# A change to a kernel

A Trainium2 kernel in raw Bass. Each change is traced through the code before it is run; then its result is given, and at the end why.

## The inputs

From the reference program:

~~~python
D_MODEL = 1024
BATCH = 1
SEQ = 512
DEPTH = 2
CHUNK = 64
Q_BLOCK = 128
EPS = 1e-6
SSD_HEAD_DIM = 64
SSD_WIDTH = D_MODEL // 2
SSD_HEADS = SSD_WIDTH // SSD_HEAD_DIM
SSD_GROUPS = 2
SSD_STATE = 64
CONV_WIDTH = 4
XBC_WIDTH = SSD_WIDTH + 2 * SSD_GROUPS * SSD_STATE
POOL_WINDOWS = (2, 4, 8, 16)
POOL_GROUPS = len(POOL_WINDOWS)
POOL_WIDTH = D_MODEL // 4
POOL_GROUP_DIM = POOL_WIDTH // POOL_GROUPS
SB_HEAD_DIM = 64
SB_WIDTH = D_MODEL // 4
SB_HEADS = SB_WIDTH // SB_HEAD_DIM
MIX_WIDTH = SSD_WIDTH + POOL_WIDTH + SB_WIDTH
IN_WIDTH = SSD_WIDTH + XBC_WIDTH + SSD_HEADS + POOL_WIDTH + 3 * SB_WIDTH
PEER_HEADS = 8
PEER_TOPK = 16
N_KEYS = 128
N_EXPERTS = N_KEYS * N_KEYS
PEER_QDIM = 256
PEER_HALF = PEER_QDIM // 2
PEER_BLOCK = 128
kernel_name = "hybrid_ssd_pool_stickbreak_peer"
_drawn_inputs = setup_inputs
def setup_inputs(seed: int = 0):
    key = jax.random.key(seed)
    ks = jax.random.split(key, 22)
    L, D = DEPTH, D_MODEL
    f32 = jnp.float32
    nrm = jax.random.normal
    dt0 = jnp.exp(jax.random.uniform(ks[9], (L, SSD_HEADS), f32,
                                     float(np.log(1e-3)), float(np.log(1e-1))))
    return {
        'x': nrm(ks[0], (BATCH, SEQ, D), f32),
        'c': nrm(ks[1], (BATCH, D), f32),
        'ada_w': nrm(ks[2], (L, D, 6 * D), f32) * (0.5 * D ** -0.5),
        'ada_b': nrm(ks[3], (L, 6 * D), f32) * 0.01,
        'mix_norm_g': 1.0 + 0.05 * nrm(ks[4], (L, D), f32),
        'ffn_norm_g': 1.0 + 0.05 * nrm(ks[5], (L, D), f32),
        'w_in': nrm(ks[6], (L, D, IN_WIDTH), f32) * D ** -0.5,
        'conv_w': nrm(ks[7], (L, CONV_WIDTH, XBC_WIDTH), f32) * CONV_WIDTH ** -0.5,
        'conv_b': nrm(ks[8], (L, XBC_WIDTH), f32) * 0.01,
        'dt_bias': dt0 + jnp.log(-jnp.expm1(-dt0)),
        'a_log': jnp.log(jax.random.uniform(ks[10], (L, SSD_HEADS), f32, 1.0, 16.0)),
        'd_skip': 1.0 + 0.05 * nrm(ks[11], (L, SSD_HEADS), f32),
        'ssd_norm_g': 1.0 + 0.05 * nrm(ks[12], (L, SSD_WIDTH), f32),
        'pool_w': nrm(ks[13], (L, POOL_GROUPS, POOL_GROUP_DIM, POOL_GROUP_DIM), f32) * POOL_GROUP_DIM ** -0.5,
        'pool_scale': 1.0 + 0.1 * nrm(ks[14], (L, POOL_WIDTH), f32),
        'w_out': nrm(ks[15], (L, MIX_WIDTH, D), f32) * MIX_WIDTH ** -0.5,
        'peer_wq': nrm(ks[16], (L, D, PEER_HEADS * PEER_QDIM), f32) * D ** -0.5,
        'peer_keys': nrm(ks[17], (L, PEER_HEADS, 2, N_KEYS, PEER_HALF), f32) * PEER_HALF ** -0.5,
        'peer_u': nrm(ks[18], (L, N_EXPERTS, D), f32) * D ** -0.5,
        'peer_v': nrm(ks[19], (L, N_EXPERTS, D), f32),
        'final_norm_g': 1.0 + 0.05 * nrm(ks[20], (D,), f32),
    }
def setup_inputs(seed=0):
    import zlib
    import numpy as np
    out = dict(_drawn_inputs(seed))
    spreads = {}
    factors = {'conv_b': 3.489}
    for name, (base, spread) in spreads.items():
        noise = np.random.default_rng([zlib.crc32(name.encode()), seed]).standard_normal(out[name].shape)
        drawn = base * np.exp(spread * noise) if base else spread * noise
        out[name] = jnp.asarray(drawn.astype(out[name].dtype))
    for name, factor in factors.items():
        out[name] = (out[name] * factor).astype(out[name].dtype)
    return out
~~~

## The kernel

This version passes the check below. Parts that the changes do not touch are left out, as marked.

~~~python
from contextlib import ExitStack
import concourse.bass as bass
from concourse import mybir
F32 = mybir.dt.float32
F32R = mybir.dt.float32r
U32 = mybir.dt.uint32
ALU = mybir.AluOpType
ACT = mybir.ActivationFunctionType
AX = mybir.AxisListType
P = 128
LAYERS = 2
D = 1024
KT = D // P
T = 512
NT = T // P
EPS = 1e-6
HEADS = 8
# ... lines 18 to 25 left out
N_Q = 16
N_KEYS = 128
OUT0 = N_IN
WQ0 = OUT0 + N_OUT
U0 = WQ0 + N_Q
# ... lines 31 to 34 left out
PAD = 16
PJW = PAD + T
ADA_SETS = 3
ADA_COLS = 2 * D
ADA_GROUPS = ADA_COLS // T
# ... lines 40 to 42 left out
FIRST_ADA = (0, 2, 1, 4, 3, 6, 5, 7)
assert sorted(FIRST_ADA) == list(range(KT))
SEGS = 16
PH = 8
# ... lines 47 to 94 stand in the diff
          ("w_dt", KT * HEADS), ("pool_w", 2 * P)]
PCOL = {}
_c = 0
for _n, _w in PARAMS:
    PCOL[_n] = (_c, _w)
# ... lines 100 to 104 left out
assert [c for n in range(N_Q - 1) for c in chunks_of(n)] == list(range(GAP_ADA, ADA_CHUNKS))
# ... lines 106 to 112 left out
class Steps:
    def __init__(self, eng, sem, settled=None):
        self.eng, self.sem, self.settled, self.n = eng, sem, settled, 0
    def settle(self):
        self.eng.sem_inc(self.settled, 1)
    def mark(self, ins):
        ins.then_inc(self.sem, 1)
        self.n += 1
        return self.n
    def link(self, ins):
        ins.then_inc(self.sem, 1)
        self.n += 1
        self.eng.wait_ge(self.sem, self.n)
def build(nc, xT, cT, final_g, adaw, wst, params, keysT, u_0, u_1, v_0, v_1, g_dram, a_dram, outT):
    u_rows, v_rows = (u_0, u_1), (v_0, v_1)
    ctx = ExitStack()
    with ctx:
        def sb(name, shape, dt=F32, where=ctx):
            return where.enter_context(nc.sbuf_tensor(name, shape, dt))
        def sem(name):
            return ctx.enter_context(nc.semaphore(name))
        ident = sb("ident", [P, P])
        tri_le = sb("tri_le", [P, P])
        tri_ge = sb("tri_ge", [P, P])
# ... lines 137 to 143 stand in the diff
        par = sb("par", [P, NPAR])
# ... lines 145 to 150 stand in the diff
        w_hi = [sb(f"w_hi{s}", [P, KT, P], F32R) for s in range(2)]
        w_lo = [sb(f"w_lo{s}", [P, KT, P], F32R) for s in range(2)]
# ... lines 153 to 184 left out
        h32 = sb("h32", [P, KT, T], where=mixer)
# ... lines 186 to 217 left out
        mixer.close()
        mixed = h32
        router = ExitStack()
        sb("r_pad", [P, N_IN * PJW], where=router)
        sb("r_h32", [P, KT * T], where=router)
        sb("r_nrm", [P, 4 * T], where=router)
# ... lines 224 to 235 stand in the diff
        gcoef = sb("gcoef", [P, UG], where=router)
        router.close()
        r2 = ExitStack()
        i16 = sb("i16", [P, 2, NT, TOPK], U32, where=r2)
        sc2 = sb("sc2", [P, NT, N_KEYS], where=r2)
        cand = sb("cand", [P, PH, TOPK * TOPK], where=r2)
# ... lines 242 to 245 left out
        pick = sb("pick", [P, HK, TOPK], where=r2)
        route = sb("route", [P, 3, HK], where=r2)
        gsum = sb("gsum", [P, 2, PH], where=r2)
        r2.close()
        r3 = ExitStack()
        oneh = [sb(f"oneh{s}", [P, 2, QUAD, P], where=r3) for s in range(2)]
        stage = [sb(f"stage{s}", [P, N_KEYS, GCHUNK], where=r3) for s in range(2)]
# ... lines 253 to 266 stand in the diff
        ada_buf = sb("ada_buf", [P, ADA_SLOTS, ADA_COLS], where=late)
        sb("to_rows", [P, 29728 - 29056], where=late)
        ada_row = [sb(f"ada_row{s}", [P, T], where=late) for s in range(2)]
        late.close()
        def row_place(n):
            return h32[:, 5 + n, :] if n in (1, 2) else ada_row[n % 2][:, :]
        before_att = ExitStack()
        sb("to_zs", [P, 28192], where=before_att)
        pooled = sb("pooled", [P, 2, T], where=before_att)
        dt_part = pooled[:, 0, :]
        before_att.close()
        bank = [ctx.enter_context(nc.psum_tensor(f"bank{i}", [P, T], F32)) for i in range(8)]
# ... lines 279 to 309 left out
        s_dve = sem("dve_steps")
# ... lines 311 to 371 left out
        s_rt = sem("route_ready")
        s_rtt = sem("route_transposed")
        s_idx = sem("route_rows_ready")
        s_oh = sem("one_hots_ready")
        s_gh = sem("gated_one_hots_ready")
        s_hsh = sem("gather_rhs_shifted")
# ... lines 378 to 383 stand in the diff
        s_gm = sem("gate_matrices_done")
        s_gv = sem("gate_matrices_taken")
        s_gst = [sem(f"gates_stored{s}") for s in range(2)]
        s_gin = [sem(f"gates_in{s}") for s in range(2)]
        s_ast = [sem(f"act_stored{s}") for s in range(2)]
        s_ain = [sem(f"act_in{s}") for s in range(2)]
        s_cp = sem("coef_product_ready")
# ... lines 391 to 405 left out
        def _(sp):
            sp.dma_start(cond[:, :], cT).then_inc(s_cin, 16)
            for h in range(2):
                half = slice(h * KT // 2, (h + 1) * KT // 2)
                sp.dma_start(x[:, half, :], xT[:, half, :]).then_inc(s_in[h], 16)
# ... lines 411 to 419 left out
            def load_acts(l, g):
                s = g % 2
                if g >= 2:
                    sp.wait_ge(s_cp, l * N_KEYS + (g - 1) * GROUP)
                for q in range(2):
                    sp.wait_ge(s_ast[q], (l * GROUPS + g + 1) * 16)
# ... lines 426 to 432 left out
            sp.dma_start(par[:, :], params[0]).then_inc(s_par, 16)
            for k in (1, 3, 5):
                sp.dma_start(ada_place(k), adaw[0, k]).then_inc(s_ada0[k], 16)
            load_w(0, 0)
            sp.dma_start(ada_place(7), adaw[0, 7]).then_inc(s_ada0[7], 16)
            load_w(0, 1)
            load_w(0, 2)
            sp.dma_start(fin_g[:, :], final_g).then_inc(s_fgin, 16)
            for l in range(LAYERS):
                for n in range(0 if l > 0 else RAWS, STREAM):
                    if l > 0 and n == RAWS:
                        sp.wait_ge(s_gate, l + 1)
                        sp.dma_start(par[:, :], params[l]).then_inc(s_par, 16)
                    if n == OUT0 + 5:
                        sp.wait_ge(s_ymix, l + 1)
# ... lines 448 to 454 stand in the diff
                    if n == U0 + GATE1 + 12:
                        load_acts(l, 1)
                    if n == U0 + GATE1 + 14:
                        load_gates(l, 1)
                    if EV0 + 6 <= n < STREAM - 2 and (n - EV0 + 2) % GROUP == 0:
# ... lines 460 to 464 left out
            for k in range(KT):
                sp.wait_ge(s_fin, k + 1)
                sp.dma_start(outT[:, k, :], x[:, k, :]).then_inc(s_ret, 16)
            sp.wait_ge(s_ret, KT * 16)
        @block.gpsimd
        def _(pool):
# ... lines 471 to 473 left out
            pool.memset(ident[:, :], 0.0).then_inc(s_const, 1)
            pool.memset(tri_le[:, :], 1.0).then_inc(s_const, 1)
            pool.memset(tri_ge[:, :], 1.0).then_inc(s_const, 1)
# ... lines 477 to 483 stand in the diff
                               base=0, pattern=[[-1, P]], channel_multiplier=1).then_inc(s_const, 1)
            pool.affine_select(out=tri_le[:, :], in_=tri_le[:, :], compare_op=ALU.is_ge, fill=0.0,
                               base=0, pattern=[[1, P]], channel_multiplier=-1).then_inc(s_const, 1)
            pool.affine_select(out=tri_ge[:, :], in_=tri_ge[:, :], compare_op=ALU.is_ge, fill=0.0,
                               base=0, pattern=[[-1, P]], channel_multiplier=1).then_inc(s_const, 1)
            pool.affine_select(out=tri_lt[:, :], in_=tri_lt[:, :], compare_op=ALU.is_gt, fill=0.0,
                               base=0, pattern=[[1, P]], channel_multiplier=-1).then_inc(s_const, 1)
# ... lines 491 to 509 left out
                                   ALU.subtract).then_inc(s_wl, 1)
            def gather(l, k):
# ... lines 512 to 517 stand in the diff
                    in_offset=bass.IndirectOffsetOnAxis(ap=gidx[:, k % UG:k % UG + 1], axis=0)
                ).then_inc(s_g[n % RING], 16)
# ... lines 520 to 537 left out
        def _(act):
# ... lines 539 to 574 left out
            for l in range(LAYERS):
# ... lines 576 to 695 left out
                for n in range(N_Q):
# ... lines 697 to 699 left out
                    nc.scalar.activation(qT[:, s, :], bank[s][:, :], ACT.Copy).then_inc(s_taken, 1)
# ... lines 701 to 706 left out
                for n in range(N_KEYS):
                    for q in quads_of(n):
                        act.wait_ge(s_oh, l * QUADS + q + 1)
                        for t in range(QUAD):
                            oh = oneh[q % OH_SLOTS][:, 1, t, :]
                            ins = nc.scalar.activation(oh, oh, ACT.Copy, scale=idxT[:, 2, q * QUAD + t:q * QUAD + t + 1])
                        ins.then_inc(s_gh, 1)
# ... lines 714 to 717 left out
                    nc.scalar.activation(act_out[:, p % 2, n % 2, :], bank[n % 2][:, 0:TD], ACT.Gelu).then_inc(s_taken, 1)
                    if n == 1:
# ... lines 720 to 741 stand in the diff
                        e = slice(part * STORE_KEYS, (part + 1) * STORE_KEYS)
                        act.wait_ge(s_gv, l * QUADS + (c + 1) * CHUNK_QUADS + 2)
                        act.dma_start(g_dram[c][:, e, :].rearrange("p e t -> p (e t)"),
                                      stage[c % 2][:, e, :].rearrange("p e t -> p (e t)")).then_inc(s_gst[c % 2], 16)
                    if n >= N_KEYS - 2:
                        b = n - (N_KEYS - 2)
                        act.wait_ge(s_cp, l * N_KEYS + b + 1)
                        nc.scalar.activation(c_hi[:, b, :], coef[:, b, :], ACT.Copy).then_inc(s_chi, 1)
                act.wait_ge(s_gd, l * GATHERS + UG)
                nc.scalar.activation(gcoef[:, :], gact[:, :], ACT.Gelu).then_inc(s_ga, 1)
                for b in range(N_KEYS):
                    if b + 2 < N_KEYS:
                        act.wait_ge(s_cp, l * N_KEYS + b + 3)
                        nc.scalar.activation(c_hi[:, (b + 2) % GROUP, :], coef[:, b % 2, :], ACT.Copy).then_inc(s_chi, 1)
# ... lines 756 to 764 left out
        def _(pe):
            mm = nc.tensor.matmul
# ... lines 767 to 806 left out
            for l in range(LAYERS):
# ... lines 808 to 1109 left out
                def u_tile(n, s):
                    project(l, U0 + n, s, tokens=slice(TG, T))
                def route_rows(tt):
                    pe.wait_ge(s_rt, l * (NT - 1) + tt)
# ... lines 1114 to 1119 stand in the diff
                if l == 0:
                    modulation(1, 1, 4)
                    modulation(1, 2, 4)
                else:
# ... lines 1124 to 1130 stand in the diff
                        u_tile(i * 2 + j, j)
# ... lines 1132 to 1146 stand in the diff
                            pe.wait_ge(s_gh, l * QUADS + u + 1 + i * per)
                            pe.wait_ge(s_gv, l * QUADS + u + 1 + i * per)
                            for t in range(QUAD):
# ... lines 1150 to 1155 stand in the diff
                def v_block(b, j, first=False, final=False):
                    pe.wait_ge(s_wh, l * STREAM + b + (EV0 + 1))
                    pe.wait_ge(s_wl, l * STREAM + b + (EV0 + 1))
                    pe.wait_ge(s_coef, l * N_KEYS + b + 1)
                    for k in (2, 3, 4, 5, 6, 7, 0, 1) if first else range(KT):
                        if first and k < 2:
                            pe.wait_ge(s_taken, l * TAKEN + TAKEN + 1 + k)
                        for w, c in ((w_hi, c_hi), (w_hi, c_lo), (w_lo, c_hi)):
                            last = mm(bank[k][:, TG:T], w[j % 2][:, k, :], c[:, j, :],
                                      start=(first and w is w_hi and c is c_hi), stop=(final and w is w_lo))
# ... lines 1166 to 1172 stand in the diff
                pe.wait_ge(s_gv, l * QUADS + QUADS + 2)
                if l == 0:
                    pe.wait_ge(s_modr, 1)
                for j in range(GROUP):
                    v_block(j, j, first=(j == 0))
# ... lines 1178 to 1186 left out
        def _(dve):
# ... lines 1188 to 1207 left out
            def modulated(l, which):
# ... lines 1209 to 1213 left out
                for k in range(KT):
                    dve.wait_ge(s_hh, l * HI_PARTS + (which * (KT + 4) + k + 1))
                    v.scalar_tensor_tensor(hL[:, k, :], h32[:, k, :], mod[:, 3 * which, k:k + 1],
                                           hH[:, k, :].bitcast(F32), ALU.add, ALU.subtract).then_inc(s_rhs, 1)
# ... lines 1218 to 1220 left out
            for j, p0, w in ((0, 0, 2), (0, 64, 4), (1, 0, 8), (1, 64, 16)):
                ins = v.tensor_scalar(inv_count[p0:p0 + 64, j, :], inv_count[p0:p0 + 64, j, :], float(w), None, ALU.min)
            ins.then_inc(s_const, 1)
            dve.wait_ge(s_const, 12)
# ... lines 1225 to 1230 stand in the diff
            for l in range(LAYERS):
                dve.wait_ge(s_par, (l + 1) * 16)
                v.memset(pj[:, 0:CONVS, 0:PAD], 0.0)
                v.memset(pj[:, XP0:XP0 + 2, 0:PAD], 0.0)
# ... lines 1235 to 1241 left out
                sums = bank[4] if l == 0 else mod_raw
# ... lines 1243 to 1249 left out
                for k in range(KT):
                    ins = v.tensor_scalar(h32[:, k, :], h32[:, k, :], mod[:, 0, k:k + 1], None, ALU.add)
                ins.then_inc(s_h32, 1)
                q = lambda n: tiny[:, n, :]
                def conv(j):
                    dve.wait_ge(s_taken, l * TAKEN + (XS0 + j + 3))
                    src = lambda w: pj[:, XS0 + j, PAD - 3 + w:PJW - 3 + w]
# ... lines 1257 to 1325 left out
                def scan_matrix(tt):
# ... lines 1327 to 1330 left out
                    for g in range(2):
                        dve.wait_ge(s_exp, l * 8 + tt * 2 + g + 1)
                        v.tensor_tensor(smat[:, g, :].rearrange("p (h c) -> p h c", h=4),
                                        seg[:, g, :].rearrange("p (h c) -> p h c", h=4),
                                        cbm[:, g, tt, :].unsqueeze(1).broadcast_to([P, 4, P]), ALU.mult).then_inc(s_sm, 1)
                def scan_taken(tt):
                    dve.wait_ge(s_y, l * NT + tt + 1)
                    if tt < NT - 1:
                        for g in range(2):
# ... lines 1340 to 1342 left out
                            if tt == 0:
                                ins = v.tensor_copy(st, gain)
                            else:
                                total = tiny[r, 13, tt * HEADS + 4 * g:tt * HEADS + 4 * g + 4].unsqueeze(2).broadcast_to([64, 4, HD])
                                link(v.tensor_tensor(st, st, total, ALU.mult))
                                ins = v.tensor_tensor(st, st, gain, ALU.add)
                            if g == 1:
                                ins.then_inc(s_st, 1)
                    if tt == 0:
                        v.tensor_copy(y_tok[:, tt, :], bank[3][:, :]).then_inc(s_yv, 1)
                    else:
                        for g in range(2):
                            c = slice(g * 256, (g + 1) * 256)
                            ins = v.tensor_tensor(heads(y_tok[:, tt, c]), heads(bank[4 + g][:, c]),
                                                  by_head(9, tt)[:, 4 * g:4 * g + 4, :], ALU.mult)
                        link(ins)
                        v.tensor_tensor(y_tok[:, tt, :], y_tok[:, tt, :], bank[3][:, :], ALU.add).then_inc(s_yv, 1)
                def zs_from(h, places, rows):
                    for i in rows:
# ... lines 1362 to 1367 stand in the diff
                    if n == 5:
                        time_step_log()
# ... lines 1370 to 1385 left out
                    if n == 13:
                        dve.wait_ge(s_pm, l + 1)
                        for j in range(2):
                            ins = v.tensor_scalar(mixed[:, 4 + j, :], bank[2 + 4 * j][:, :], pcol("pool_scale")[:, j:j + 1], None, ALU.mult)
                        ins.then_inc(s_pmv, 1)
# ... lines 1391 to 1406 left out
                    if n == 9:
                        dve.wait_ge(s_taken, l * TAKEN + (XP0 + 1 + 3))
                        link(v.tensor_tensor(pool_a[:, :, 1:], xp[:, :, 1:], xp[:, :, :PJW - 1], ALU.add))
# ... lines 1410 to 1421 stand in the diff
                    dve.wait_ge(s_yt, l * 4 + j + 1)
                    v.scalar_tensor_tensor(xbc[:, j, :], xbc[:, j, :], pcol("d_skip")[:, j:j + 1],
                                           bank[Y_BANK[j]][:, :], ALU.mult, ALU.add).then_inc(s_ydv, 1)
                dve.wait_ge(s_zsi, l + 1)
                dve.wait_ge(s_ydv, l * 4 + 4)
                for j in range(4):
                    v.tensor_tensor(xbc[:, j, :], xbc[:, j, :], pj[:, Z0 + j, PAD:PJW], ALU.mult).then_inc(s_ygv, 1)
# ... lines 1429 to 1432 left out
                def att_keep(h):
# ... lines 1434 to 1436 left out
                    for i in range(NT):
                        ins = v.tensor_tensor(lk[:, O4[i]:O4[i] + P], lk[:, O4[i]:O4[i] + P], tri_lt[:, :], ALU.mult)
                    ins.then_inc(s_nlk, 1)
                def att_arg(h):
                    w = arg[h % 2]
                    dve.wait_ge(s_cum, l * 4 + h + 1)
                    for i in range(NT):
                        b, o = ATT_BANK[h % 2][i]
                        ins = v.tensor_tensor(w[:, O4[i]:O4[i] + W4[i]], zs[h][:, O4[i]:O4[i] + W4[i]],
                                              bank[b][:, o:o + W4[i]], ALU.subtract)
                    link(ins)
                    for i in range(NT):
                        ins = v.tensor_scalar(w[:, O4[i]:O4[i] + P], w[:, O4[i]:O4[i] + P], 0.0, None, ALU.min)
                    ins.then_inc(s_arg, 1)
                def att_masked(h):
                    w = arg[h % 2]
                    dve.wait_ge(s_w, l * 4 + h + 1)
                    for i in range(NT):
                        ins = v.tensor_tensor(w[:, O4[i]:O4[i] + P], w[:, O4[i]:O4[i] + P], tri_lt[:, :], ALU.mult)
# ... lines 1456 to 1543 left out
                lo(l, WQ0)
                lo(l, WQ0 + 1)
# ... lines 1546 to 1553 stand in the diff
                rest = (sc2[:, :, :], cand2[:, 0:2, :].rearrange("p h (a b) -> p (h a) b", a=2))
                def index_rows(n):
# ... lines 1556 to 1558 left out
                for n in range(N_Q + 1):
                    first = second = 0
                    if n < N_Q - 1:
                        lo(l, WQ0 + n + 3)
                    if n < N_Q:
                        dve.wait_ge(s_sc, l * N_Q + n + 3)
                        steps.settle()
                        first = mark(each(lambda tt: v.max(topv[:, tt, n, 0:8], scored(n, tt))))
                    if n >= 2:
                        dve.wait_ge(s_dve, listed)
                        first = mark(index_rows(n - 2))
# ... lines 1570 to 1573 left out
                    if n < N_Q:
                        dve.wait_ge(s_dve, first)
# ... lines 1576 to 1585 left out
                link(index_rows(N_Q - 1))
                steps.settle()
# ... lines 1588 to 1603 stand in the diff
                    n = l * QUADS + q
                    if n >= OH_SLOTS:
                        dve.wait_ge(s_gm, n - OH_SLOTS + 1)
                    full = [P, 2, QUAD, P]
                    v.tensor_tensor(oneh[q % OH_SLOTS][:, :, :, :], iota[:, :].unsqueeze(1).unsqueeze(1).broadcast_to(full),
                                    idxT[:, 0:2, q * QUAD:(q + 1) * QUAD].unsqueeze(3).broadcast_to(full),
                                    ALU.is_equal).then_inc(s_oh, 1)
# ... lines 1611 to 1613 left out
                for tt in range(NT):
# ... lines 1615 to 1636 left out
                    for a in range(2):
                        pk = pick[:, :, :]
                        pk4 = pick[:, :, :].rearrange("p (h k) j -> p h k j", h=PH)
                        link(v.tensor_tensor(pk, pos_at[:, a, :].unsqueeze(2).broadcast_to([P, HK, TOPK]),
                                             iota[:, 0:TOPK].unsqueeze(1).broadcast_to([P, HK, TOPK]), ALU.is_equal))
                        link(v.tensor_tensor(pk4, pk4, rows_at[:, :, a, :].unsqueeze(2).broadcast_to(full), ALU.mult))
                        if a == 0 and tt >= 2:
                            dve.wait_ge(s_rtt, l * (NT - 1) + tt - 1)
                        link(v.reduce_sum(route[:, a, :], pk, AX.X))
# ... lines 1646 to 1678 stand in the diff
                    if n == GATE0 - 1:
# ... lines 1680 to 1691 stand in the diff
                k = 0
                for b in range(N_KEYS):
# ... lines 1694 to 1706 left out
                for k in range(KT):
# ... lines 1708 to 1711 left out
                    v.scalar_tensor_tensor(x[:, k, :], bank[k][:, :], mod[:, 5, k:k + 1], x[:, k, :],
                                           ALU.mult, ALU.add).then_inc(s_x, 1)
# ... lines 1714 to 1723 left out
def kernel(**inputs):
# ... lines 1725 to 1769 left out
        "u_0": a["peer_u"][0], "u_1": a["peer_u"][1], "v_0": a["peer_v"][0], "v_1": a["peer_v"][1],
    }
# ... lines 1772 to 1778 stand in the diff
    r = run_bass_kernel_spmd(nc, [arrays], core_ids=[0])
    got = r.results[0]["outT"]
    return got.transpose(2, 1, 0).reshape(1, T, D)
~~~

## The check

Each version is built for the chip and then run in the instruction-level simulator with its race detector on. The run must end, and the outputs must be finite and agree with the reference within bounds. A version can fail by a data race, a semaphore race, a deadlock, NaN or inf, wrong values, a read of memory that it has not written, or a refusal by the build. The simulator fills memory that was never written with NaN and refuses most reads of bytes that still belong to an earlier tile.

## Change 1, to the kernel above

~~~diff
--- before.py
+++ after.py
@@ -47,48 +47,53 @@
 TOPK = 16
 HK = PH * TOPK
 assert HK == P
-TG = P
+EXTRA = 16
+TG = P + EXTRA
 TD = T - TG
 RAWS = 3
 GROUP = 4
 GROUPS = N_KEYS // GROUP
 GCHUNK = 64
-GCHUNKS = TD // GCHUNK
+GSTORED = 4
+GLAST = TD - 5 * GCHUNK
 QUAD = 4
 QUADS = TD // QUAD
 CHUNK_QUADS = GCHUNK // QUAD
+assert GLAST % QUAD == 0 and 0 < GLAST <= GCHUNK
 PICK_TILES = 10
 GATE0 = 44
-GATE1 = 108
+GATE1 = 106
 GATE_LOOP = 8
 OH_SLOTS = 4
 POOL_LO0 = U0 + 2
-POOL_LO1 = U0 + NT * PICK_TILES + 2
+GATHER0 = 37
+POOL_LO1 = U0 + GATHER0 + 2
 def quads_of(n):
     if not GATE0 <= n < GATE1:
         return []
     i = n - GATE0
     first = i // 2 * 3 + i % 2
-    return [first] if i % 2 == 0 else [first, first + 1]
+    return [q for q in ([first] if i % 2 == 0 else [first, first + 1]) if q < QUADS]
 assert [q for n in range(N_KEYS) for q in quads_of(n)] == list(range(QUADS))
 STORES = 4
 STORE_KEYS = N_KEYS // STORES
 def stores_of(n):
-    return [(c, part) for c in range(GCHUNKS) for part in range(STORES)
+    return [(c, part) for c in range(GSTORED) for part in range(STORES)
             if (c + 1) * CHUNK_QUADS - 1 in quads_of(n - part)]
-assert sum(len(stores_of(n)) for n in range(N_KEYS)) == GCHUNKS * STORES
+assert sum(len(stores_of(n)) for n in range(N_KEYS)) == GSTORED * STORES
 RING = 5
-UG = HK
+UG = HK + EXTRA
 GATHERS = 2 * UG
-PICKED = NT * PICK_TILES
 U_GATHERS = [0] * N_KEYS
-for _n in range(PICKED, GATE1):
-    U_GATHERS[_n] = 1 if _n < GATE0 or len(quads_of(_n + 1)) == 2 and _n % GATE_LOOP else 2
-for _n in range(GATE1, N_KEYS):
-    U_GATHERS[_n] = 1
-U_GATHERS[PICKED] += UG - sum(U_GATHERS)
-assert sum(U_GATHERS) == UG
-V_GATHERS = [0] + [2 if _b in (2, 4) else 1 for _b in range(1, N_KEYS - 1)] + [0]
+for _n in range(GATHER0, GATE0):
+    U_GATHERS[_n] = 2
+for _n in range(GATE0, GATE1):
+    U_GATHERS[_n] = 2 if len(quads_of(_n + 1)) < 2 or _n % GATE_LOOP == 0 else 1
+for _n in range(GATE1, N_KEYS - 1):
+    U_GATHERS[_n] = 2 if _n % 3 == 2 else 1
+U_GATHERS[GATHER0] += UG - sum(U_GATHERS)
+assert sum(U_GATHERS) == UG and U_GATHERS[N_KEYS - 1] == 0, sum(U_GATHERS)
+V_GATHERS = [0] + [2 if _b % 7 == 2 else 1 for _b in range(1, N_KEYS - 1)] + [0]
 assert sum(V_GATHERS) == UG
 PARAMS = [("ada_b", 48), ("g_mix", KT), ("g_ffn", KT), ("conv_w", 24), ("conv_b", 6), ("ssd_g", 4),
           ("pool_scale", 2), ("d_skip", 4), ("dt_bias", HEADS), ("a_log", HEADS),
@@ -137,7 +142,10 @@
         tri_lt = sb("tri_lt", [P, P])
         ones = sb("ones", [P, P])
         iota = sb("iota", [P, P])
-        inv_count = sb("inv_count", [P, 2, T])
+        inv_count = sb("inv_count", [P, 2, PAD])
+        htok2 = sb("htok2", [P, D])
+        slot_of = sb("slot_of", [P, PH])
+        token_of = sb("token_of", [P, EXTRA])
         x = sb("x", [P, KT, T])
         cond = sb("cond", [P, KT])
         fin_g = sb("fin_g", [P, KT])
@@ -145,6 +153,10 @@
         mod = sb("mod", [P, 6, KT])
         mod_raw = sb("mod_raw", [P, 6 * KT])
         gs = sb("gs", [P, 2, KT])
+        over_h = ExitStack()
+        vacc = sb("vacc", [P, D], where=over_h)
+        vacc2 = sb("vacc2", [P, D], where=over_h)
+        over_h.close()
         hH = sb("hH", [P, KT, T], F32R)
         hL = sb("hL", [P, KT, T], F32R)
         w_raw = sb("w_raw", [P, RAWS, D])
@@ -224,12 +236,14 @@
         keys = sb("keys", [P, SEGS, N_KEYS], where=router)
         qT = sb("qT", [P, 2, T], where=router)
         idxT = sb("idxT", [P, 3, TD], where=router)
-        sb("r_idx", [P, 3 * TG], where=router)
+        spread = sb("spread", [P, P], where=router)
+        sb("r_idx", [P, 3 * TG - P], where=router)
         topv = sb("topv", [P, NT, SEGS, TOPK], where=router)
         topi = sb("topi", [P, NT, SEGS, TOPK], where=router)
         act_out = sb("act_out", [P, 2, 2, TD], where=router)
         ring = sb("ring", [P, RING, D], where=router)
         htok = sb("htok", [P, D], where=router)
+        coef = htok[:, 0:2 * TD].rearrange("p (s t) -> p s t", s=2)
         gidx = sb("gidx", [P, UG], U32, where=router)
         ggate = sb("ggate", [P, UG], where=router)
         gact = sb("gact", [P, UG], where=router)
@@ -253,14 +267,13 @@
         sb("r3_idx", [P, 20256 - 18432], where=r3)
         oneh += [sb(f"oneh{s}", [P, 2, QUAD, P], where=r3) for s in range(2, OH_SLOTS)]
         r3.close()
+        last_gates = stage[1][:, :, :].rearrange("p e t -> p (e t)")[:, 0:N_KEYS * GLAST].rearrange("p (e t) -> p e t", e=N_KEYS)
         ex = ExitStack()
-        gates = [sb(f"gates{s}", [P, GCHUNKS, GROUP, GCHUNK], where=ex) for s in range(2)]
+        gates = [sb(f"gates{s}", [P, GSTORED, GROUP, GCHUNK], where=ex) for s in range(2)]
+        sb("ex_to_last", [P, 16384 - 2048], where=ex)
         act_in = [sb(f"act_in{s}", [P, 2, 2, TD], where=ex) for s in range(2)]
         c_hi = sb("c_hi", [P, GROUP, TD], F32R, where=ex)
         c_lo = sb("c_lo", [P, GROUP, TD], F32R, where=ex)
-        sb("ex_to_nrm", [P, 13600 - 9216], where=ex)
-        vacc = sb("vacc", [P, D], where=ex)
-        coef = sb("coef", [P, 2, TD], where=ex)
         ex.close()
         late = ExitStack()
         sb("late_pad", [P, 22912], where=late)
@@ -378,6 +391,9 @@
         s_htr = sem("gather_rhs_transposed")
         s_htv = sem("gather_rhs_ready")
         s_gidx = sem("gather_rows_known")
+        s_xtr = sem("extra_rows_spread")
+        s_gidx2 = sem("extra_gather_rows_known")
+        s_htr2 = sem("extra_gather_rhs_spread")
         s_g = [sem(f"gathered{s}") for s in range(RING)]
         s_gd = sem("gathered_used")
         s_ga = sem("gather_gelu_ready")
@@ -448,7 +464,8 @@
                         sp.dma_start(keys[:, :, :], keysT[l]).then_inc(s_keys, 16)
                     if n == U0 + GATE1 + 8:
                         for s in range(2):
-                            sp.wait_ge(s_gst[s], (l + 1) * (GCHUNKS // 2) * STORES * 16)
+                            sp.wait_ge(s_gst[s], (l + 1) * (GSTORED // 2) * STORES * 16)
+                        sp.wait_ge(s_gv, (l + 1) * QUADS + 2)
                         load_acts(l, 0)
                     if n == U0 + GATE1 + 10:
                         load_gates(l, 0)
@@ -477,7 +494,7 @@
             pool.memset(tri_lt[:, :], 1.0).then_inc(s_const, 1)
             pool.iota(iota[:, :], pattern=[[1, P]], base=0, channel_multiplier=0,
                       allow_small_or_imprecise_dtypes=True).then_inc(s_const, 1)
-            pool.iota(inv_count[:, :, :], pattern=[[0, 2], [1, T]], base=1, channel_multiplier=0,
+            pool.iota(inv_count[:, :, :], pattern=[[0, 2], [1, PAD]], base=1, channel_multiplier=0,
                       allow_small_or_imprecise_dtypes=True).then_inc(s_const, 1)
             pool.wait_ge(s_const, 7)
             pool.affine_select(out=ident[:, :], in_=ident[:, :], compare_op=ALU.not_equal, fill=1.0,
@@ -512,6 +529,8 @@
                 n = l * GATHERS + k
                 if n >= RING:
                     pool.wait_ge(s_gd, n - RING + 1)
+                if k == HK:
+                    pool.wait_ge(s_gidx2, l + 1)
                 rows = u_rows[l] if k < UG else v_rows[l]
                 pool.indirect_dma_start(
                     out=ring[:, n % RING, :], out_offset=None, in_=rows[:, :],
@@ -720,22 +739,28 @@
                         act.wait_ge(s_htr, l + 1)
                         for h in range(2):
                             nc.scalar.activation(htok[:, h * T:(h + 1) * T], bank[6 + h][:, :], ACT.Copy).then_inc(s_htv, 1)
+                    if n == 2 * PICK_TILES + 1:
+                        act.wait_ge(s_htr2, l + 1)
+                        for h in range(2):
+                            nc.scalar.activation(htok2[:, h * T:(h + 1) * T], bank[6 + h][:, :], ACT.Copy).then_inc(s_htv, 1)
                     tt, m = n // PICK_TILES, n % PICK_TILES
                     if tt < NT and m == (6 if tt == 0 else 4):
                         act.wait_ge(s_shift, l * NT + tt + 1)
                         nc.scalar.activation(bestv[:, :, :], bestv[:, :, :], ACT.Exp).then_inc(s_gexp, 1)
                     if 2 <= tt <= NT and m == 1:
                         act.wait_ge(s_rtt, l * (NT - 1) + tt - 1)
-                        nc.scalar.activation(idxT[:, :, (tt - 2) * P:(tt - 1) * P],
-                                             bank[2][:, 0:3 * P].rearrange("p (a b) -> p a b", a=3),
+                        t0 = EXTRA if tt == 2 else 0
+                        nc.scalar.activation(idxT[:, :, (tt - 2) * P - EXTRA + t0:(tt - 1) * P - EXTRA],
+                                             bank[2][:, 0:3 * P].rearrange("p (a b) -> p a b", a=3)[:, :, t0:P],
                                              ACT.Copy).then_inc(s_idx, 1)
                     for q in quads_of(n):
                         c, i = q // CHUNK_QUADS, q % CHUNK_QUADS
-                        if i == 0 and l * GCHUNKS + c >= 2:
-                            act.wait_ge(s_gst[c % 2], (l * (GCHUNKS // 2) + c // 2) * STORES * 16)
+                        if i == 0 and c >= 2:
+                            act.wait_ge(s_gst[c % 2], (l * (GSTORED // 2) + c // 2) * STORES * 16)
+                        home = stage[c % 2] if c <= GSTORED else last_gates
                         act.wait_ge(s_gm, l * QUADS + q + 1)
                         nc.scalar.activation(
-                            stage[c % 2][:, :, i * QUAD:(i + 1) * QUAD].rearrange("p e t -> p t e"),
+                            home[:, :, i * QUAD:(i + 1) * QUAD].rearrange("p e t -> p t e"),
                             bank[2 + q % 2][:, :].rearrange("p (t e) -> p t e", t=QUAD),
                             ACT.Copy).then_inc(s_gv, 1)
                     for c, part in stores_of(n):
@@ -1114,6 +1139,16 @@
                     for a in range(3):
                         last = nc.tensor.transpose(bank[2][:, a * P:(a + 1) * P], route[:, a, :], ident[:, :])
                     last.then_inc(s_rtt, 1)
+                def extra_rhs():
+                    pe.wait_ge(s_htv, l * 4 + 2)
+                    for k in range(KT):
+                        last = mm(bank[6 + k // 4][:, k % 4 * P:(k % 4 + 1) * P],
+                                  htok2[:, k * P:(k + 1) * P], ident[:, :],
+                                  start=True, stop=True)
+                    last.then_inc(s_htr2, 1)
+                def extra_rows():
+                    mm(bank[3][:, 0:3 * HK], spread[0:32, :],
+                       route[0:32, :, :].rearrange("p a j -> p (a j)"), start=True, stop=True).then_inc(s_xtr, 1)
                 u_tile(0, 0)
                 scores(N_Q - 1, 1)
                 u_tile(1, 1)
@@ -1124,7 +1159,7 @@
                     pe.wait_ge(s_arg, l * 4 + 4)
                 pe.wait_ge(s_hsh, l + 1)
                 for k in range(KT):
-                    last = nc.tensor.transpose(bank[6 + k // 4][:, k % 4 * P:(k % 4 + 1) * P], h32[:, k, 0:TG], ident[:, :])
+                    last = nc.tensor.transpose(bank[6 + k // 4][:, k % 4 * P:(k % 4 + 1) * P], h32[:, k, 0:P], ident[:, :])
                 last.then_inc(s_htr, 1)
                 with pe.Fori(1, PICK_TILES) as i:
                     for j in range(2):
@@ -1132,15 +1167,19 @@
                 for tt in range(2, NT + 1):
                     u_tile(tt * PICK_TILES, 0)
                     u_tile(tt * PICK_TILES + 1, 1)
+                    if tt == 2:
+                        extra_rhs()
                     route_rows(tt - 1)
+                    if tt == 2:
+                        extra_rows()
                     with pe.Fori(tt * PICK_TILES // 2 + 1, (tt + 1) * PICK_TILES // 2 if tt < NT else GATE0 // 2) as i:
                         for j in range(2):
                             u_tile(i * 2 + j, j)
                 pe.wait_ge(s_idx, l * (NT - 1) + NT - 1)
                 steps.settle()
                 per = GATE_LOOP // 2 * 3
-                with pe.Fori(0, (GATE1 - GATE0) // GATE_LOOP) as i:
-                    for j in range(GATE_LOOP):
+                def gate_tiles(i, tiles):
+                    for j in range(tiles):
                         u_tile(i * GATE_LOOP + (GATE0 + j), j % 2)
                         for u in quads_of(GATE0 + j):
                             pe.wait_ge(s_oh, l * QUADS + u + 1 + i * per)
@@ -1150,6 +1189,19 @@
                                 last = mm(bank[2 + u % 2][:, t * P:(t + 1) * P], oneh[u % OH_SLOTS][:, 0, t, :],
                                           oneh[u % OH_SLOTS][:, 1, t, :], start=True, stop=True)
                             last.then_inc(s_gm, 1)
+                loops = (GATE1 - GATE0) // GATE_LOOP
+                with pe.Fori(0, loops) as i:
+                    gate_tiles(i, GATE_LOOP)
+                for n in range(GATE0 + loops * GATE_LOOP, GATE1):
+                    u_tile(n, n % 2)
+                    for u in quads_of(n):
+                        pe.wait_ge(s_oh, l * QUADS + u + 1)
+                        pe.wait_ge(s_gh, l * QUADS + u + 1)
+                        pe.wait_ge(s_gv, l * QUADS + u + 1)
+                        for t in range(QUAD):
+                            last = mm(bank[2 + u % 2][:, t * P:(t + 1) * P], oneh[u % OH_SLOTS][:, 0, t, :],
+                                      oneh[u % OH_SLOTS][:, 1, t, :], start=True, stop=True)
+                        last.then_inc(s_gm, 1)
                 with pe.Fori(GATE1 // 2, N_KEYS // 2) as i:
                     for j in range(2):
                         u_tile(i * 2 + j, j)
@@ -1166,7 +1218,8 @@
                         if final:
                             if k == 0:
                                 pe.wait_ge(s_gd, (l + 1) * GATHERS)
-                            last = nc.tensor.transpose(bank[k][:, 0:TG], vacc[:, k * P:(k + 1) * P], ident[:, :])
+                            nc.tensor.transpose(bank[k][:, 0:P], vacc[:, k * P:(k + 1) * P], ident[:, :])
+                            last = mm(bank[k][:, P:TG], vacc2[:, k * P:(k + 1) * P], token_of[:, :], start=True, stop=True)
                             if k < KT - 1:
                                 last.then_inc(s_out, 1)
                     last.then_inc(s_tile, 1)
@@ -1225,6 +1278,8 @@
             v.reciprocal(inv_count[:, :, :], inv_count[:, :, :]).then_inc(s_const, 1)
             dve.wait_ge(s_const, 13)
             v.reduce_sum(dt_sum, ident[:, :].rearrange("p (j r) -> p r j", j=4)[:, 0:HEADS, :], AX.X).then_inc(s_const, 1)
+            v.reduce_sum(slot_of[:, :], ident[:, :].rearrange("p (s j) -> p s j", s=PH), AX.X)
+            v.reduce_sum(token_of[:, :], ident[:, :].rearrange("p (s j) -> p j s", s=PH), AX.X)
             v.memset(eps_x, D * EPS).then_inc(s_const, 1)
             v.memset(eps_y, 2 * P * EPS).then_inc(s_const, 1)
             v.memset(tiny[:, 15, 0:1], 0.0).then_inc(s_gate, 1)
@@ -1362,6 +1417,10 @@
                         b, o = places[i]
                         ins = v.tensor_scalar(zs[h][:, O4[i]:O4[i] + W4[i]], bank[b][:, o:o + W4[i]], HD ** -0.5, None, ALU.mult)
                     return ins
+                def averaged(p0, j, src):
+                    r = slice(p0, p0 + 64)
+                    v.tensor_tensor(pooled[r, j, 0:PAD], src[r, j, PAD:2 * PAD], inv_count[r, j, :], ALU.mult)
+                    return v.tensor_scalar(pooled[r, j, PAD:], src[r, j, 2 * PAD:], inv_count[r, j, PAD - 1:PAD], None, ALU.mult)
                 for n in range(N_IN):
                     if n == 4:
                         time_step_exp()
@@ -1410,12 +1469,12 @@
                         link(v.tensor_tensor(pool_b[:, :, 3:], pool_a[:, :, 3:], pool_a[:, :, 1:PJW - 2], ALU.add))
                     if n == 10:
                         for p0, j, src in ((0, 0, pool_a), (64, 0, pool_b)):
-                            v.tensor_tensor(pooled[p0:p0 + 64, j, :], src[p0:p0 + 64, j, PAD:], inv_count[p0:p0 + 64, j, :], ALU.mult)
+                            averaged(p0, j, src)
                         link(v.tensor_tensor(pool_c[:, 1, 7:], pool_b[:, 1, 7:], pool_b[:, 1, 3:PJW - 4], ALU.add))
                     if n == 11:
                         link(v.tensor_tensor(pool_a[:, 1, 15:], pool_c[:, 1, 15:], pool_c[:, 1, 7:PJW - 8], ALU.add))
                         for p0, j, src in ((0, 1, pool_c), (64, 1, pool_a)):
-                            ins = v.tensor_tensor(pooled[p0:p0 + 64, j, :], src[p0:p0 + 64, j, PAD:], inv_count[p0:p0 + 64, j, :], ALU.mult)
+                            ins = averaged(p0, j, src)
                         link(ins)
                         v.tensor_tensor(pooled[:, :, :], pooled[:, :, :], xp[:, :, PAD:], ALU.subtract).then_inc(s_pool, 1)
                 for j in range(4):
@@ -1546,8 +1605,12 @@
                 normed(2 * l + 1)
                 modulated(l, 1)
                 dve.wait_ge(s_rhs, l * RHS_PARTS + RHS_PARTS)
-                v.tensor_tensor(h32[:, :, 0:TG], h32[:, :, 0:TG], mod[:, 3, :].unsqueeze(2).broadcast_to([P, KT, TG]),
-                                ALU.add).then_inc(s_hsh, 1)
+                link(v.tensor_tensor(h32[:, :, 0:TG], h32[:, :, 0:TG], mod[:, 3, :].unsqueeze(2).broadcast_to([P, KT, TG]),
+                                     ALU.add))
+                v.tensor_copy(spread[:, :].rearrange("p (s j) -> p s j", s=PH),
+                              ident[:, 0:EXTRA].unsqueeze(1).broadcast_to([P, PH, EXTRA]))
+                v.tensor_copy(htok2[:, :].rearrange("p (k s j) -> p k s j", k=KT, s=PH),
+                              h32[:, :, P:TG].unsqueeze(2).broadcast_to([P, KT, PH, EXTRA])).then_inc(s_hsh, 1)
                 each = lambda f: [f(tt) for tt in range(NT)][-1]
                 mark = steps.mark
                 scored = lambda n, tt: bank[2 + n % 2][:, tt * P:(tt + 1) * P]
@@ -1588,16 +1651,18 @@
                 def gather_u(k):
                     n = l * GATHERS + k
                     dve.wait_ge(s_g[n % RING], (n // RING + 1) * 16)
-                    v.tensor_tensor_reduce(ring[:, n % RING, :], ring[:, n % RING, :], htok[:, :], 1.0, 0.0,
+                    rhs = htok if k < HK else htok2
+                    v.tensor_tensor_reduce(ring[:, n % RING, :], ring[:, n % RING, :], rhs[:, :], 1.0, 0.0,
                                            ALU.mult, ALU.add, gact[:, k:k + 1]).then_inc(s_gd, 1)
                 def gather_v(k):
                     n = l * GATHERS + UG + k
                     dve.wait_ge(s_g[n % RING], (n // RING + 1) * 16)
-                    if k == 0:
-                        ins = v.tensor_scalar(vacc[:, :], ring[:, n % RING, :], gcoef[:, 0:1], None, ALU.mult)
+                    acc = vacc if k < HK else vacc2
+                    if k in (0, HK):
+                        ins = v.tensor_scalar(acc[:, :], ring[:, n % RING, :], gcoef[:, k:k + 1], None, ALU.mult)
                     else:
                         dve.wait_ge(s_gd, n)
-                        ins = v.scalar_tensor_tensor(vacc[:, :], ring[:, n % RING, :], gcoef[:, k:k + 1], vacc[:, :],
+                        ins = v.scalar_tensor_tensor(acc[:, :], ring[:, n % RING, :], gcoef[:, k:k + 1], acc[:, :],
                                                      ALU.mult, ALU.add)
                     ins.then_inc(s_gd, 1)
                 def one_hots(q):
@@ -1646,33 +1711,50 @@
                     dve.wait_ge(s_gexp, l * NT + tt + 1)
                     link(v.reduce_sum(gsum[:, 0, :], bestv[:, :, :], AX.X))
                     link(v.reciprocal(gsum[:, 1, :], gsum[:, 0, :]))
-                    gate = ggate[:, :] if tt == 0 else route[:, 2, :]
+                    gate = ggate[:, 0:HK] if tt == 0 else route[:, 2, :]
                     ins = v.tensor_tensor(gate.rearrange("p (h k) -> p h k", h=PH), bestv[:, :, :],
                                           gsum[:, 1, :].unsqueeze(2).broadcast_to([P, PH, TOPK]), ALU.mult)
                     if tt == 0:
-                        v.scalar_tensor_tensor(gidx[:, :], route[:, 0, :], float(N_KEYS), route[:, 1, :],
+                        v.scalar_tensor_tensor(gidx[:, 0:HK], route[:, 0, :], float(N_KEYS), route[:, 1, :],
                                                ALU.mult, ALU.add).then_inc(s_gidx, 1)
                     else:
                         ins.then_inc(s_rt, 1)
                     if tt == 0:
                         dve.wait_ge(s_gidx, l + 1)
+                def extra_gathers():
+                    dve.wait_ge(s_xtr, l + 1)
+                    own = pick[:, 0:3 * PH, :]
+                    sums = pick[:, 3 * PH:3 * PH + 3, :]
+                    link(v.tensor_tensor(own.rearrange("p (a s) r -> p a s r", a=3),
+                                         bank[3][:, 0:3 * HK].rearrange("p (a s r) -> p a s r", a=3, s=PH),
+                                         slot_of[:, :].unsqueeze(1).unsqueeze(3).broadcast_to([P, 3, PH, EXTRA]), ALU.mult))
+                    link(v.reduce_sum(sums, own.rearrange("p (a s) r -> p a r s", a=3), AX.X))
+                    v.tensor_copy(ggate[:, HK:UG], sums[:, 2, :])
+                    v.scalar_tensor_tensor(gidx[:, HK:UG], sums[:, 0, :], float(N_KEYS), sums[:, 1, :],
+                                           ALU.mult, ALU.add).then_inc(s_gidx2, 1)
                 def coefs(b):
                     g, j = b // GROUP, b % GROUP
                     s = g % 2
                     if j == 0:
                         dve.wait_ge(s_gin[s], (l * (GROUPS // 2) + g // 2 + 1) * 16)
                         dve.wait_ge(s_ain[s], (l * (GROUPS // 2) + g // 2 + 1) * 16)
-                    v.tensor_tensor(coef[:, b % 2, :].rearrange("p (c t) -> p c t", c=GCHUNKS),
-                                    act_in[s][:, j // 2, j % 2, :].rearrange("p (c t) -> p c t", c=GCHUNKS),
-                                    gates[s][:, :, j, :], ALU.mult).then_inc(s_cp, 1)
+                    act = act_in[s][:, j // 2, j % 2, :]
+                    cut = (GSTORED * GCHUNK, (GSTORED + 1) * GCHUNK)
+                    v.tensor_tensor(coef[:, b % 2, 0:cut[0]].rearrange("p (c t) -> p c t", c=GSTORED),
+                                    act[:, 0:cut[0]].rearrange("p (c t) -> p c t", c=GSTORED),
+                                    gates[s][:, :, j, :], ALU.mult)
+                    v.tensor_tensor(coef[:, b % 2, cut[0]:cut[1]], act[:, cut[0]:cut[1]], stage[0][:, b, :], ALU.mult)
+                    v.tensor_tensor(coef[:, b % 2, cut[1]:TD], act[:, cut[1]:TD], last_gates[:, b, :],
+                                    ALU.mult).then_inc(s_cp, 1)
                 def coef_low(b):
                     dve.wait_ge(s_chi, l * N_KEYS + b + 1)
                     v.tensor_tensor(c_lo[:, b % GROUP, :], coef[:, b % 2, :], c_hi[:, b % GROUP, :].bitcast(F32),
                                     ALU.subtract).then_inc(s_coef, 1)
                 k = 0
-                dve.wait_ge(s_htv, 2 * l + 2)
+                extra_gathers()
+                dve.wait_ge(s_htv, 4 * l + 4)
                 dve.wait_ge(s_wl, l * STREAM + POOL_LO1)
-                for n in range(NT * PICK_TILES, N_KEYS):
+                for n in range(GATHER0, N_KEYS):
                     for _ in range(U_GATHERS[n]):
                         gather_u(k)
                         k += 1
@@ -1680,12 +1762,14 @@
                         dve.wait_ge(s_idx, l * (NT - 1) + NT - 1)
                     for q in quads_of(n + 1):
                         one_hots(q)
+                    if n == N_KEYS - 2:
+                        dve.wait_ge(s_gv, (l + 1) * QUADS + 2)
                     if n >= N_KEYS - 2:
                         coefs(n - (N_KEYS - 2))
                     lo(l, U0 + n + 2)
                     if n >= N_KEYS - 2:
                         coef_low(n - (N_KEYS - 2))
-                    if l == 0 and n == NT * PICK_TILES:
+                    if l == 0 and n == GATHER0:
                         dve.wait_ge(s_adam, 2 * ADA_SETS)
                         v.tensor_copy(mod_raw[:, :], bank[4][:, 0:6 * KT]).then_inc(s_modr, 1)
                 assert k == UG
@@ -1772,7 +1856,7 @@
     arrays = {k: np.ascontiguousarray(v) for k, v in arrays.items()}
     nc = bacc.Bacc("TRN2", target_bir_lowering=False, num_devices=1)
     aps = [nc.dram_tensor(k, v.shape, F32, kind="ExternalInput").ap() for k, v in arrays.items()]
-    g_dram = nc.dram_tensor("gate_matrices", (GCHUNKS, P, N_KEYS, GCHUNK), F32).ap()
+    g_dram = nc.dram_tensor("gate_matrices", (GSTORED, P, N_KEYS, GCHUNK), F32).ap()
     a_dram = nc.dram_tensor("activations", (N_KEYS // 2, P, 2, TD), F32).ap()
     out = nc.dram_tensor("outT", (P, KT, T), F32, kind="ExternalOutput").ap()
     build(nc, *aps, g_dram, a_dram, out)
~~~

### Trace

1. Hunks in order.
- Constants: TG=144, TD=368, GSTORED=4, GLAST=48, QUADS=92, GATE1=106, UG=144, GATHER0=37, new gather schedules.
- SBUF: `inv_count` shrinks; `htok2`, `slot_of`, `token_of` are added; `vacc`/`vacc2` go over `hH`; `spread` goes inside `r_idx`; `coef` goes over `htok`; `last_gates` goes over `stage[1]`; `ex` is laid out again.
- Semaphores: `s_xtr`, `s_gidx2`, `s_htr2`.
- SP: `s_gst` counts, a new `s_gv` wait. Pool: short iota, `s_gidx2` wait at k=128.
- ACT: `htok2` copy at n=21, `idxT` offsets, gate home.
- PE: `extra_rhs` (banks 6, 7), `extra_rows` (bank 3), gate loop tail, final `vacc2` matmul.
- DVE: `slot_of`/`token_of`, `averaged`, `spread`/`htok2` copies, two accumulators, `extra_gathers`, split `coefs`, gathers from n=37.
- Host: smaller `g_dram`.

2. Schedules. For n=104, i=60 gives quad 90; n=105 gives 91, and 92 is filtered, so 0..91 are covered. `U_GATHERS`: 37..43 give 14. Tiles 44..105 have 31 odd ones at 2, 8 even ones at 2 (48, 56, ..., 104) and 23 at 1, which is 101. Tiles 106..126 give 21+7=28. The total is 143, and the top-up adds 1, making 144. `V_GATHERS`: 126 plus 18 values with b%7==2 (2..121) is 144. The asserts hold. The PE loop runs 7 trips, tiles 44..99, with `per`=12 (a multiple of both 4 and 2, so slots and banks match), then 100..105 unrolled with absolute quads.

3. Router layout in fp32 columns, working back from `r3_idx` ending at 20256: `idxT` 18720..19824, `spread` ..19952, `r_idx` (304) ..20256. `topv` and `topi` reach 22304, `act_out` (1472) 23776, `ring` 28896, `htok` 29920, and four 144-wide buffers 30496. In `ex`, `gates` fill 0..2048 and the pad reaches 16384; `act_in` reaches 19328, `c_hi` 20800, `c_lo` 22272. `last_gates` is 10240..16384. Could `act_in` hit live `stage[1]` or `idxT`? SP waits both `s_gst` at (l+1)*128 and `s_gv` at (l+1)*92+2 before `load_acts`, so the stores, one-hots and gated copies are over. `gates` over `oneh0/1` load after the same wait. This closes.

4. Stage homes. c=2 waits (2l+1)*64, c=4 and c=5 wait (2l+2)*64, which are the counts after the stores of c-2. c=4 goes to `stage[0]` and c=5, i=0..11, to 48 columns of `last_gates`. DVE waits `s_gv` at (l+1)*92+2 at n=126 before `coefs(0)`. No stores of c=4 or 5 exist, and `coefs` reads both in place with cuts 256, 320, 368. Closed.

5. `coef` over `htok`: the last `htok` read is gather k=127; k>=128 reads `htok2`. `coefs(0)` comes at n=126, behind DVE's `s_g` waits for the later gathers, the last of which Pool issues only after `s_gd` counts gather k=127. `U_GATHERS[127]` is 0. Closed by `rhs = htok if k < HK else htok2`.

6. `vacc` over `hH`: does PE still read `hH` at the first V gather? `lo(l, U0 + n + 2)` at n=127 refills the `w_lo` slot that tile 127 used. The body of `lo` is left out, but it must already guard that slot. The V gathers follow it. The final transposes precede the final `s_tile`, which the next layer's norm follows.

7. Extra token algebra. `spread[t, s*16+j]` is `ident[t, j]`; rows 16..31 are zero there. `extra_rows` therefore puts `route[j]` on partition (s, j). The product with `slot_of[p, s']` and the sum over s' leaves slots s*16+r of token 128+j, for gather k=128+r. `htok2` is copied as (k, s, j) and turned by `mm(..., ident)`, so its row (s, j) is token 128+j. The final `mm(bank[k][:, P:TG], vacc2, token_of)` sums the slot groups. Its `start=True` clears bits and not data, by the Trainium skill's PSUM page, and the bank's sums are complete by then. `idxT` columns 0:112, 112:240 and 240:368 match tiles 1 to 3. Values close.

8. Banks. `extra_rhs` waits `s_htv` at 4l+2, after ACT's two copies out of banks 6 and 7. ACT at n=21 waits `s_htr2`, and PE issues that after `u_tile(21)`, so there is no cycle. Bank 3: DVE's reads of the scores of n=15 precede `s_rt`. The next writer, quad 1, waits `s_oh`, which follows the linked bank-3 read in `extra_gathers`. Closed.

9. Readers of `route`. PE at tt=2 issues `route_rows(1)`: wait `s_rt` at 3l+1, three transposes, `last.then_inc(s_rtt, 1)`, so `s_rtt` is 3l+1. Only then comes `extra_rows()`, which reads `route[0:32, :, :]` and increments `s_xtr`. On DVE at tt=2, a=0: `dve.wait_ge(s_rtt, l * (NT - 1) + tt - 1)`, value 3l+1, then `v.reduce_sum(route[:, a, :], pk, AX.X)`. Is the overwrite held until the new read ends? That `s_rtt` value is met by the transposes, before the matmul completes. `s_xtr` is awaited only in `extra_gathers`, called after the four-tile pick loop.

10. Does something else order it? DVE's wait on `s_gexp` for tt=2 does imply ACT passed tile 24, hence PE passed `extra_rows`. It stands after both reductions, so it protects `route[:, 2, :]` only. Low halves of tiles U0+2..U0+38 look to be Pool's (`POOL_LO1`), so no slot wait of DVE appears in the picks. Lines 1615 to 1636 are left out; the printed lines from the `a` loop to the `s_gexp` wait contain nothing but `s_rtt` and DVE's own links. `route[:, 0, :]` and `[:, 1, :]` on partitions 0..31 are therefore read by PE and written by DVE with no order between them. At tt=3 the wait for 3l+2 comes after `extra_rows` in PE order, so only tt=2 is exposed, once per layer.

11. Remaining places. `inv_count[..., PAD-1:PAD]` is 1/w, since min(16, w)=w. `s_htv` gives 4 per layer and DVE waits 4l+4. Pool waits `s_gidx2` at k=128, and DVE produces it before any `gather_u`, so no cycle shows. Persistent SBUF grows by 1048-992=56 columns, 224 bytes, while `ex` stays below the old router end.

12. Weighing: layouts, counts and values close. The one open item is `extra_rows` reading `route` after the increment that frees it for DVE. A detector working from ordering would meet it at layer 0, tt=2. An unseen wait in the pick loop, or a detector that judges only real overlap, would let it pass. The forecast is a data race.

Verdict before the run: it fails with a data race (chance of passing: 30 in 100).

### Result

The version failed with a data race.

~~~text
RaceCondition: Single-core race (core 0)
WRITE(route) without proper synchronization with prior op READ(route) which is PE instruction #2074, but this WRITE is only synchronized with PE instructions through #2073.
Prior Instruction I-11716 :  PE Matmult out=[dt.float32@bank3_set:[[512, 128], [1, 384]]] in=[dt.float32@route_set:[[384, 32], [1, 384]], dt.float32@spread_set:[[128, 32], [1, 128]]] start_tensor_calc=True stop_tensor_calc=True tile_size=(32, 128) tile_position=(0, 0)  update:S[extra_rows_spread]++1
Current Instruction I-17528 : DVE TensorReduce wait:S[route_transposed]>=1 out=[dt.float32@route_set:[[384, 128], [1, 128]]] in=[dt.float32@pick_set:[[2048, 128], [16, 128], [1, 16]]] op=AluOpType.add axis=AxisListType.X  update:S[dve_steps]++1
~~~

## Trying a fix

Step 9 found this fault. The READ is `extra_rows()`, PE #2074, which signals only `S[extra_rows_spread]`. The WRITE is DVE's `reduce_sum` into `route[:, 0, :]` at tt=2, whose wait `S[route_transposed]>=1` covers PE through #2073, the last transpose.

~~~diff
--- before.py
+++ after.py
@@ -1708,4 +1708,6 @@
                         if a == 0 and tt >= 2:
                             dve.wait_ge(s_rtt, l * (NT - 1) + tt - 1)
+                        if a == 0 and tt == 2:
+                            dve.wait_ge(s_xtr, l + 1)
                         link(v.reduce_sum(route[:, a, :], pk, AX.X))
                     dve.wait_ge(s_gexp, l * NT + tt + 1)
~~~

The wait for `s_xtr` at l+1 orders all three overwrites of `route` at tt=2 after the matmul. It adds no cycle: the later `s_gexp` wait of tt=2 already needs PE past `extra_rows`, and DVE signals only its own steps in between. At tt=3 the order is already there. The remaining risk is a second fault behind this one, likely in the reused memory: `vacc` over `hH` rests on the left-out body of `lo`. Chance of passing: 77 in 100.

The patched version passed the check.

The run confirms the order of `route`'s reader and writer, and likewise that no cycle arose; it does not show the left-out guard in `lo` itself, and the patched version was not run on a chip. The argument that the `s_gexp` wait needs PE past `extra_rows` rests on ACT's wait for tile 24, which must stand in the left-out lines 714 to 717. The patch cures the fault, and the later `s_xtr` wait in `extra_gathers` is already met.

## Why change 1 failed

The deciding rule, from the code and the message, is that a semaphore value frees a buffer only for reads up to the increment. Before the change the last transpose was the last reader, so `s_rtt` covered every read of `route` by PE. A chip is exposed too: the Trainium skill's architecture overview calls unsynced concurrent access to the same memory a real hazard. Whether the two overlap there is not run.

The trace in hindsight. Step 9 decided it, by setting the old increment before the new read. Step 10 rightly showed that the `s_gexp` wait comes too late for the two reductions, and the same wait shows why the patch closes no cycle. Recounted: 143+1 U gathers, 126+18 V gathers, `last_gates` 10240..16384 and 56 added columns all stand.

Step 6 rested on the left-out body of `lo`, and step 10 on the unprinted start of the pick loop. The message settles the second: nothing there ordered the write after the matmul. The patched version keeps the layouts, schedules and gate homes of steps 2 to 8, so the check found no fault in them. The trace named no second fault, and none showed.

To carry over. When a change adds a reader of a buffer that is refilled, check that the refill is ordered after the completion of the new read, directly or through other waits, and not only after an older read placed before it.
